# A change to a kernel

A Trainium2 kernel in raw Bass. Each change is traced through the code before it is run; then its result is given, and at the end why.

## The inputs

From the reference program:

~~~python
D_MODEL = 1024
BATCH = 1
SEQ = 512
DEPTH = 2
CHUNK = 64
MEM_LEN = 256
SGU_BLOCK = 128
A_GROUPS = 4
A_WIDTH = D_MODEL // 2
A_GROUP_DIM = A_WIDTH // A_GROUPS
POOL_WINDOWS = (2, 4, 8, 16)
B_WIDTH = D_MODEL // 2
B_GROUP_DIM = B_WIDTH // len(POOL_WINDOWS)
C_WIDTH = D_MODEL
CONV_K = 3
XATTN_HEADS = 4
XATTN_HEAD_DIM = D_MODEL // XATTN_HEADS
D_FF = ((8 * D_MODEL // 3 + 127) // 128) * 128
FFN_CONV_K = 3
LN_EPS = 1e-5
DEEPNORM_ALPHA = (2 * DEPTH) ** 0.25
DEEPNORM_BETA = (8 * DEPTH) ** -0.25
N_EVEN = (DEPTH + 1) // 2
N_ODD = DEPTH // 2
DEPTH_2 = 1
HEAD_DIM = 64
D_RWKV = 512
D_ATT = 512
D_MIX = D_RWKV + D_ATT
N_RWKV_HEADS = D_RWKV // HEAD_DIM
N_ATT_HEADS = D_ATT // HEAD_DIM
LORA_W = 64
LORA_A = 64
N_LEFT_CHUNKS = 8
BAND = (N_LEFT_CHUNKS + 1) * CHUNK
REL_CLIP = 128
N_REL = CHUNK + REL_CLIP
RMS_EPS = 1e-6
GN_EPS = 64e-5
D_SHIFT = 4 * D_RWKV + LORA_W + LORA_A
D_IN = D_SHIFT + 4 * D_ATT
_drawn_inputs = setup_inputs
def setup_inputs(seed=0):
    out = dict(first_inputs(seed))
    for name, value in second_inputs(seed + 1).items():
        if name != "x":
            out[name + "_2"] = value
    return out
def setup_inputs(seed=0):
    import zlib
    import numpy as np
    out = dict(_drawn_inputs(seed))
    spreads = {}
    factors = {'sgu_ln_g': 7.416,
     'sgu_ln_b': 8.0,
     'sgu_b': 2.964,
     'ffn_conv_b': 8.0,
     'b_ada_2': 4.616,
     'w2_2': 5.457,
     'k_k_2': 39.01,
     'k_a_2': 6.187,
     'lnx_g_2': 4.535,
     'lnx_b_2': 26.996,
     'q_norm_g_2': 8.0,
     'k_norm_g_2': 8.0,
     'rel_bias_2': 6.832}
    for name, (base, spread) in spreads.items():
        noise = np.random.default_rng([zlib.crc32(name.encode()), seed]).standard_normal(out[name].shape)
        drawn = base * np.exp(spread * noise) if base else spread * noise
        out[name] = jnp.asarray(drawn.astype(out[name].dtype))
    for name, factor in factors.items():
        out[name] = (out[name] * factor).astype(out[name].dtype)
    return out
~~~

## The kernel

This version passes the check below. Parts that the changes do not touch are left out, as marked.

~~~python
from contextlib import ExitStack
import concourse.bass as bass
from concourse import mybir
F = mybir.dt.float32
FR = mybir.dt.float32r
ALU = mybir.AluOpType
ACT = mybir.ActivationFunctionType
AX = mybir.AxisListType
P = 128
D = 1024
T = 512
DFF = 2816
ALPHA = 4.0 ** 0.25
NR = 4
NH = 5
# ... lines 16 to 29 left out
    def up(self, *names):
        self.n += self.step
        for name in names:
            self.values[name] = self.n
        self.latest[self.engine] = (self.sem, self.n)
        return self.sem, self.step
    def at(self, name):
        return self.sem, 1 if self.counted is None else self.counted[name]
class Banks:
# ... lines 39 to 41 left out
    def take(self, name):
        i = self.idle.pop(0)
        self.former[name], self.holder[i], self.place[name] = self.holder.get(i), name, i
        return self.tiles[i]
    def back(self, *names):
        self.idle += [self.place[name] for name in names]
    def tile(self, name):
        return self.tiles[self.place[name]]
    def vacant(self, name):
        old = self.former[name]
        if old is None or self.counted is None:
            return []
        return [self.counted[old]]
    def empties(self, name, sig, *events):
        got = sig.up(*events)
        self.values[name] = (sig.sem, sig.n)
        return got
def build(nc, I, out):
    with ExitStack() as ctx:
# ... lines 61 to 70 left out
        SCR = sb("SCR", [P, 3136])
        CST = sb("CST", [P, 144])
        VEC = sb("VEC", [P, 384])
        SM = sb("SM", [P, 256])
        with ExitStack() as operands:
            XH, XL = [operands.enter_context(nc.sbuf_tensor(name, [P, 8, T], FR)) for name in ("XH", "XL")]
# ... lines 77 to 88 left out
        d_tok = [nc.dram_tensor(f"token_sums{l}", (11, P, 768), F, kind="Internal").ap() for l in range(2)]
# ... lines 90 to 95 left out
        for engines in (None, nc):
            latest, sigs = {}, {}
            def sig(name, engine, step=1):
                if name not in sigs:
                    sigs[name] = Sig(semaphore(name), step, engine, latest, counted and counted[0][name])
                return sigs[name]
# ... lines 102 to 115 left out
def programs(nc, I, out, sig, ps, latest, XR, XH, XL, RAW, WH, WL, VH, VL, MH, ML, GB, BIG, BIGR, LATE, LATER, LAST, SCR, SCRR, CST,
# ... lines 117 to 123 left out
    def big(off, n, a=None):
        v = BIG[:, off:off + n]
        return v if a is None else v.rearrange("p (a b) -> p a b", a=a)
# ... lines 127 to 131 left out
    vcol, rows_of = {}, {}
    for name, n in VEC_ROWS:
        vcol[name] = sum(k for _, k in VEC_ROWS[:len(vcol)])
    def vec(name, j=0):
        return VEC[:, vcol[name] + j:vcol[name] + j + 1]
    chunks, first = [], {}
    def w_cols(w, k0, pieces):
        v = w[k0:k0 + 256, :].rearrange("(k p) n -> p k n", p=P)
        at, got = 0, []
# ... lines 141 to 143 left out
        chunks.append((got, at, None))
    def w_block(stage, w, c0, n=512, rows=1024):
        first[stage] = len(chunks)
        for k in range(0, rows, 256):
            w_cols(w, k, [(c0, n)])
    def w_columns(stage, w, c0, n, wide=128):
        first[stage] = len(chunks)
        for c in range(c0, c0 + n, wide):
            for r in range(0, 1024, 131072 // wide):
                chunks.append(([(None, wide, w[r:r + 131072 // wide, c:c + wide].rearrange("(k p) n -> p k n", p=P))], 512, None))
    def w_keys(l, *parts):
        for n in parts:
            w_columns(("kvk", l, n), I["xa_wkv"][l], 128 * n, 128)
    def w_values(l, *parts):
# ... lines 158 to 164 stand in the diff
        first["ffn", l] = len(chunks)
        w = I["ffn_w_down"][l]
        for name, k in FAST:
            if name == "a":
                chunks.append(([((0, 1), 512, w[128 * k:128 * k + 128, 0:512].unsqueeze(1)),
# ... lines 170 to 178 stand in the diff
    w_keys(0, 0, 1, 2, 3, 4, 5, 6)
    for l in range(2):
        if l == 0:
            for b, c0 in enumerate((512, 1024, 0)):
# ... lines 183 to 187 left out
        else:
            w_keys(1, 2)
            for b, c0 in enumerate((1024, 2048, 1536, 2560, 0, 512)):
# ... lines 191 to 222 left out
    n_in2, n_out2 = first["in2", "k"], first["out2", 0]
# ... lines 224 to 234 left out
    w_hi, w_lo = sig("w_hi", "A"), sig("w_lo", "V")
    gemm, turn = sig("gemm", "PE"), sig("turn", "PE")
    x_hi, x_lo = sig("x_hi", "A"), sig("x_lo", "V")
    cst_in, vec_in = sig("cst_in", "dma", 16), sig("vec_in", "dma", 16)
    mem_in = [sig(f"mem_in{q}", "dma", 16) for q in range(2)]
    x_in = [sig(f"x_in{t}", "dma", 16) for t in range(4)]
    gb_in, mixw_in = sig("gb_in", "dma", 16), sig("mixw_in", "dma", 16)
    rel_in, rel_out, early_in = [sig(n, "dma", 16) for n in ("rel_in", "rel_out", "early_in")]
    ada_in = [sig(f"ada_in{i}", "dma", 16) for i in range(4)]
    kv_out = sig("kv_out", "A")
    start_v = sig("start_v", "V")
    ln_v, ln_g = sig("ln_v", "V"), sig("ln_g", "G")
    mix_pe, mix_a, mix_v, mix_g = sig("mix_pe", "PE"), sig("mix_a", "A"), sig("mix_v", "V"), sig("mix_g", "G")
    xa_pe, xa_a, xa_v = sig("xa_pe", "PE"), sig("xa_a", "A"), sig("xa_v", "V")
    ffn_a, ffn_v = sig("ffn_a", "A"), sig("ffn_v", "V")
# ... lines 250 to 256 stand in the diff
        while made["hi"] < min(n, n_chunks):
            i = made["hi"]
            w = chunks[i][1]
            e.wait_ge(*w_in[raw_of[i]].at(i))
            if before(half_of, i) is not None:
                e.wait_ge(*gemm.at(("used", before(half_of, i))))
            if half_of[i] > 2 and i >= n_out2:
                e.wait_ge(*x_lo.at(("y2", 7)))
            e.activation(halves_of(i)[0][:, :, 0:w], raw(i)[:, :, 0:w], ACT.Copy).then_inc(*w_hi.up(i))
            made["hi"] += 1
    def lo_to(e, n):
        while made["lo"] < min(n, n_chunks):
            i = made["lo"]
            w = chunks[i][1]
            wh, wl = halves_of(i)
            e.wait_ge(*w_hi.at(i))
            e.tensor_tensor(wl[:, :, 0:w], raw(i)[:, :, 0:w], wh[:, :, 0:w].bitcast(F),
                            ALU.subtract).then_inc(*w_lo.up(i))
            made["lo"] += 1
    def load_to(e, n):
        while made["w"] < min(n, n_chunks):
            i = made["w"]
            if before(raw_of, i) is not None:
                e.wait_ge(*w_lo.at(before(raw_of, i)))
# ... lines 281 to 297 left out
    def gemm_t(e, stage, nm, ntok=T, side=None, ready=None, order=(0, 1, 2, 3)):
        i0 = first[stage]
        bs = [ps.take((stage, m)) for m in range(nm)]
        for c in range(4):
            i = i0 + c
            wh, wl = halves_of(i)
            e.wait_ge(*w_lo.at(i))
            for m in range(nm):
# ... lines 306 to 308 left out
                for k in range(2):
                    kt = 2 * c + k
                    if ready and m == 0:
                        e.wait_ge(*ready(kt))
# ... lines 313 to 315 left out
                    if kt == 7:
                        r.then_inc(*gemm.up((stage, m), *[("used", i)] * (m == nm - 1)))
                    elif m == nm - 1 and k == 1:
                        r.then_inc(*gemm.up(("used", i)))
# ... lines 320 to 324 left out
    def gemm_c(e, stage, nm, side=None, per=2, each=iter(())):
        for m in range(nm):
# ... lines 327 to 329 left out
            e.wait_ge(*w_lo.at(i))
            for w in ps.vacant((stage, m)):
                e.wait_ge(*w)
            for kt in range(8):
                r = mm3(e, b[:, :], wh[:, kt, :], wl[:, kt, :], XH[:, kt, :], XL[:, kt, :], kt == 0, kt == 7)
                if kt == 7:
                    r.then_inc(*gemm.up((stage, m), ("used", i)))
# ... lines 337 to 340 left out
    def keys_pe(e, l, *parts, ready=None):
        for n in parts:
# ... lines 343 to 345 left out
            e.wait_ge(*w_lo.at(i))
            for w in ps.vacant(("kvk", l, n)):
                e.wait_ge(*w)
            for kt in range(8):
                if ready:
                    e.wait_ge(*ready(kt))
                r = mm3(e, b[:, 0:256], wh[:, kt, :], wl[:, kt, :], MH[:, kt, :], ML[:, kt, :], kt == 0, kt == 7)
            r.then_inc(*gemm.up(("kvk", l, n), ("used", i)))
            ps.back(("kvk", l, n))
    def values_pe(e, l, n):
        bs = [ps.take(("kvv", l, n, t)) for t in range(2)]
        for c in range(2):
            i = first["kvv", l, n] + c
            wh, wl = [columns(w, 256) for w in halves_of(i)]
            e.wait_ge(*w_lo.at(i))
            for t in range(2):
# ... lines 362 to 368 left out
                if c:
                    r.then_inc(*gemm.up(("kvv", l, n, t), *[("used", i)] * t))
                elif t:
                    r.then_inc(*gemm.up(("used", i)))
# ... lines 373 to 385 left out
    def gemm_late(e, stage, nm, turned, order=(0, 1, 2, 3), fill=None):
        i0 = first[stage]
        bs = [ps.take((stage, m)) for m in range(nm)]
        for half in range(2):
            if half and fill:
                fill()
            e.wait_ge(*x_lo.at((turned, 2 * half + 1, 1)))
            cs = slice(256 * half, 256 * half + 256)
            for c in range(4):
                i = i0 + c
                wh, wl = halves_of(i)
                if half == 0:
                    e.wait_ge(*w_lo.at(i))
                for m in range(nm):
# ... lines 400 to 402 left out
                    for k in range(2):
# ... lines 404 to 407 left out
                        if half and kt == 7:
                            r.then_inc(*gemm.up((stage, m), *[("used", i)] * (m == nm - 1)))
                        elif half and m == nm - 1 and k == 1:
                            r.then_inc(*gemm.up(("used", i)))
                if half == 0 and c in (0, 2):
                    t = 2 + c // 2
                    e.wait_ge(*ln_v.at((turned, t)))
                    turn_pe(e, turned, t)
        ps.back(*[(stage, m) for m in order])
    def gemm_n(e, stage, xs, nc4, nt=4, final=None, ready=None, side=None):
        i0 = first[stage]
        bs = [ps.take((stage, t)) for t in range(nt)]
        cut = nc4 - 4 if final else nc4
        def part(c, t):
            i = i0 + c
            wh, wl = halves_of(i)
            if t == 0:
                e.wait_ge(*w_lo.at(i))
            if c == 0:
                for w in ps.vacant((stage, t)):
                    e.wait_ge(*w)
            for k in range(2):
                kt = 2 * c + k
                if ready and t == 0:
                    e.wait_ge(*ready(kt))
                xh, xl = xs(kt, t)
                r = mm3(e, bs[t][:, :], xh, xl, wh[:, k, :], wl[:, k, :], kt == 0, kt == 2 * nc4 - 1)
            if c == nc4 - 1:
                r.then_inc(*gemm.up((stage, t), *[("used", i)] * (t == nt - 1)))
            elif t == nt - 1:
                r.then_inc(*gemm.up(("used", i)))
# ... lines 439 to 467 left out
    def turn_dve(e, n, t, hi=XH, lo=XL, halves=(0, 1)):
        for q in halves:
            e.wait_ge(*x_hi.at((n, t, q)))
            e.tensor_tensor(lo[:, 4 * q:4 * q + 4, 128 * t:128 * t + 128], k4(ps.tile((n, t, q))[:, :]),
                            hi[:, 4 * q:4 * q + 4, 128 * t:128 * t + 128].bitcast(F),
                            ALU.subtract).then_inc(*ps.empties((n, t, q), x_lo, (n, t, q)))
# ... lines 474 to 484 left out
        keys_pe(e, 0, 0, ready=lambda kt: x_lo.at(("mem", 1, kt // 4)))
# ... lines 486 to 523 left out
    def start_dve(e):
# ... lines 525 to 538 left out
        e.tensor_copy(VEC[:, :], ps.tile("vec")[:, 0:384]).then_inc(*ps.empties("vec", start_v, "vec"))
        e.wait_ge(*c_a.at("tanh"))
        e.tensor_scalar(ca, ca, 0.5, 0.5, ALU.mult, ALU.add).then_inc(*start_v.up("half"))
        e.wait_ge(*start_v.at("half"))
# ... lines 543 to 546 left out
    def vec_rows():
        def wide(v):
            return v.rearrange("a (m c) -> (a m) c", c=P)
        at = {
            "fcw0": I["ffn_conv_w"][0].rearrange("k (m c) -> (k m) c", c=P),
            "fcw1": I["ffn_conv_w"][1].rearrange("k (m c) -> (k m) c", c=P),
            "ccw": I["c_conv_w"][0].rearrange("k (m c) -> (k m) c", c=P),
            "fcb0": wide(I["ffn_conv_b"][0:1]), "fcb1": wide(I["ffn_conv_b"][1:2]),
            "rk": I["r_k_2"][0].rearrange("(a b) c -> a (b c)", b=2),
# ... lines 556 to 560 left out
        got = []
# ... lines 562 to 574 left out
    def load_gb(e, name, g, b):
        e.dma_start(GB[:, 0:D], g.partition_broadcast(P)).then_inc(*gb_in.up())
        e.dma_start(GB[:, 1024:1024 + D], b.partition_broadcast(P)).then_inc(*gb_in.up(name))
# ... lines 578 to 595 left out
    def norm_g_dve(e, x, n, t, nstat, g, loaded):
        e.wait_ge(*latest["V"])
        e.bn_aggr(mv[:, t, :], stats[:, t, 0:nstat, :]).then_inc(*ln_v.up((n, t, "aggr")))
        e.wait_ge(*ln_v.at((n, t, "aggr")))
        e.wait_ge(*loaded)
        e.scalar_tensor_tensor(out=x, in0=x, scalar=mv[:, t, 0:1], in1=g, op0=ALU.subtract,
                               op1=ALU.mult).then_inc(*ln_v.up((n, t, "g")))
    def norm_b_dve(e, x, n, t, b):
        e.wait_ge(*ln_v.at((n, t, "g")))
        e.wait_ge(*ln_g.at((n, t)))
        e.scalar_tensor_tensor(out=x, in0=x, scalar=rs[:, t:t + 1], in1=b, op0=ALU.mult,
                               op1=ALU.add).then_inc(*ln_v.up((n, t)))
    def norm_pool(e, n, t):
        e.wait_ge(*ln_v.at((n, t, "aggr")))
# ... lines 610 to 612 left out
    def ln_in_dve(e, stage, j, t):
        o = XR[:, t, 512 * j:512 * j + 512]
        e.wait_ge(*gemm.at((stage, t)))
        e.scalar_tensor_tensor(out=o, in0=o, scalar=ALPHA, in1=ps.tile((stage, t))[:, :], op0=ALU.mult,
                               op1=ALU.add).then_inc(*ps.empties((stage, t), ln_v, (stage, t, "in")))
        e.wait_ge(*ln_v.at((stage, t, "in")))
        e.bn_stats(stats[:, t, j, :], o).then_inc(*ln_v.up((stage, t, "stats")))
    def out_ln_pe(e, n, ready):
        def behind(t):
            e.wait_ge(*ln_v.at((n, t)))
            turn_pe(e, n, t)
# ... lines 624 to 628 left out
    def rows_ln_act(e, n, i):
        turn_act(e, n, 0)
        hi_to(e, i + 1 + NH)
        turn_act(e, n, 1)
        hi_to(e, i + 4 + NH)
# ... lines 634 to 815 left out
    def c_dve(e, turned):
# ... lines 817 to 845 left out
        for j in range(8):
            e.wait_ge(*x_hi.at(("c", j)))
            e.tensor_tensor(XL[:, j, :], cv[:, j, :], XH[:, j, :].bitcast(F), ALU.subtract).then_inc(*x_lo.up(("c", j)))
# ... lines 849 to 911 left out
    def cross_act(e, l, turned):
# ... lines 913 to 922 left out
        e.wait_ge(*x_lo.at(("ab" if l == 0 else "c", 7)))
# ... lines 924 to 976 left out
    def cross_dve(e, l, turned):
# ... lines 978 to 1001 left out
        def values(h):
            for d in range(2):
                e.wait_ge(*x_hi.at(("xa", l, 2 * h + d)))
                e.tensor_tensor(XL[:, 2 * h + d, :], ps.tile(("pv", l, h, d))[:, :], XH[:, 2 * h + d, :].bitcast(F),
                                ALU.subtract).then_inc(*ps.empties(("pv", l, h, d), x_lo, ("xa", l, 2 * h + d)))
# ... lines 1007 to 1030 left out
    mod = SM[:, 148:172]
# ... lines 1032 to 1043 left out
    def ada_step_pe(e):
        def step(nb, k):
            if k == 10:
# ... lines 1047 to 1050 left out
                e.wait_ge(*ada_v.at(("acc", nb, 7)))
# ... lines 1052 to 1057 left out
    def ada_step_dve(e):
        def step(nb, k):
            a = 4 * nb + k // 2
            if k == 0:
# ... lines 1062 to 1067 left out
                e.tensor_scalar(acc, ada[a % 4][:, 0, :], ca[:, 0:1], None, ALU.mult).then_inc(*ada_v.up(("acc", nb, 0)))
            elif k < 8:
                e.wait_ge(*ada_in[a % 4].at(a))
                e.wait_ge(*ada_v.at(("acc", nb, k - 1)))
                e.scalar_tensor_tensor(out=acc, in0=ada[a % 4][:, k % 2, :], scalar=ca[:, k:k + 1], in1=acc, op0=ALU.mult,
                                       op1=ALU.add).then_inc(*ada_v.up(("acc", nb, k)))
            elif k == 11:
                e.wait_ge(*ada_pe.at(nb))
                e.tensor_tensor(mod[:, 4 * nb:4 * nb + 4], VEC[:, vcol["ba"] + 4 * nb:vcol["ba"] + 4 * nb + 4],
                                ps.tile(("ada", nb))[:, 0:4], ALU.add).then_inc(*ps.empties(("ada", nb), ada_v, ("mod", nb)))
        return step
    def ada_load(e, a):
# ... lines 1080 to 1082 left out
        else:
            e.wait_ge(*ada_v.at(("acc", (a - 4) // 4, 2 * (a % 4) + 1)))
        e.dma_start(ada[a % 4], I["w_ada_2"][0][k:k + 256, c:c + 512].rearrange("(k p) n -> p k n", p=P)).then_inc(
            *ada_in[a % 4].up(a))
    hT = big(0, 11264, 22)
# ... lines 1088 to 1120 left out
        j, key = 2 * nb + i, (("up", l, nb), 2 + i)
# ... lines 1122 to 1173 left out
        e.scalar_tensor_tensor(out=c, in0=g[:, 0:512], scalar=vec(f"fcw{l}", j), in1=c, op0=ALU.mult,
                               op1=ALU.add).then_inc(*ffn_v.up(("c", l, j)))
    def gated_dve(e, l, nb, i):
        j = 2 * nb + i
        e.wait_ge(*ffn_a.at(("gelu", l, j)))
# ... lines 1179 to 1186 stand in the diff
    def token_place(l):
        return (late(1536, 512), late(2816, 256)) if l == 0 else (late(5120, 512), late(5632, 256))
    def token_sums(e, l, k):
        pair_of, last = token_place(l)
        s3, s2 = pair_of[:, 0:256], pair_of[:, 256:512]
        a11, a21, a12, a22 = hT[:, k, 0:256], hT[:, k, 256:512], hT[:, 11 + k, 0:256], hT[:, 11 + k, 256:512]
        if k:
            e.wait_ge(*tok_out.at((l, k - 1)))
# ... lines 1195 to 1201 left out
        e.tensor_tensor(a21, a21, a22, ALU.subtract).then_inc(*ffn_v.up(("s1", l, k)))
# ... lines 1203 to 1205 left out
        e.tensor_tensor(last, a12, s2, ALU.add).then_inc(*ffn_v.up(("s", l, k)))
    def token_out(e, l, k):
        pair_of, last = token_place(l)
        e.wait_ge(*ffn_v.at(("s", l, k)))
        e.dma_start(d_tok[l][k][:, 0:512], pair_of).then_inc(*tok_out.up())
# ... lines 1211 to 1218 stand in the diff
        else:
# ... lines 1220 to 1236 stand in the diff
        if n < 2:
            if l:
                return [x[:, 2 * n:2 * n + 2, :].rearrange("p a n -> p (a n)") for x in (MH, ML)]
            return [LATER[:, at:at + 512] for at in ((512, 1024), (2304, 3328))[n]]
        if name == "C":
            w = 256 * pair(q)
            return [BIGR[:, 1024 * q + i * w:1024 * q + i * w + w] for i in range(2)]
        s = RINGED.index(n) % 8
        return XH[:, s, :], XL[:, s, :]
    def item_from(n):
        name, k = ITEMS[n]
# ... lines 1248 to 1266 stand in the diff
            e.wait_ge(*(gemm.at(("kvv", 1, 3, 1)) if l else xa_pe.at(("pv", 0, 3, 1))))
        elif name == "C":
            for a in range(2 * k, 2 * k + pair(k)):
                e.wait_ge(*x_lo.at(("item", l, ITEMS.index(("A", a)))))
        elif RINGED.index(n) < 8:
            e.wait_ge(*gemm.at((("up", l, 10), 3)))
        else:
            e.wait_ge(*gemm.at(("used", first["ffn", l] + item_last(RINGED[RINGED.index(n) - 8]))))
        if name == "A":
# ... lines 1276 to 1282 stand in the diff
    def item_lo(e, l, n):
        e.wait_ge(*x_hi.at(("item", l, n)))
        hi, lo = item_home(l, n)
        e.tensor_tensor(item_view(n, lo), item_from(n), item_view(n, hi).bitcast(F), ALU.subtract).then_inc(
            *x_lo.up(("item", l, n)))
    def sums_pool(e, l, step):
        w = I["ffn_w_down"][l]
        place = {"t2": 0, "t3": 1, "t1": 2, "t4": 3}
        def part(name, g):
            return d_sum[l][6 * g:6 + 5 * g, :, place[name], :].rearrange("k p n -> p k n")
        def block(r, c, g):
            return w[1408 * r + 768 * g:1408 * r + 768 + 640 * g, 512 * c:512 * c + 512].rearrange("(k p) n -> p k n", p=P)
        def copied(name, g, src):
            e.dma_start(part(name, g), src).then_inc(*sum_in[name][g].up((l, "copy")))
        def added(name, g, src):
            e.wait_ge(*sum_in[name][g].at((l, "copy")))
            e.dma_start(part(name, g), src, accum_op=ALU.add).then_inc(*sum_in[name][g].up(l))
        for g in range(2):
            if step == 0:
                copied("t1", g, block(0, 1, g))
                copied("t3", g, block(0, 1, g))
            if step == 1:
                added("t1", g, block(0, 0, g))
                added("t3", g, block(1, 1, g))
            if step == 2:
                e.wait_ge(*sum_in["t3"][g].at(l))
                copied("t2", g, part("t3", g))
            if step == 3:
                added("t2", g, block(0, 0, g))
            if step == 4:
                e.wait_ge(*sum_in["t2"][g].at(l))
                copied("t4", g, part("t2", g))
            if step == 5:
                added("t4", g, block(1, 0, g))
# ... lines 1317 to 1330 stand in the diff
        if l == 0:
            values_pe(e, 1, 0)
        ps.back((("up", l, 10), 0), (("up", l, 10), 1))
        def operand(m, at):
            hi, lo = item_home(l, m)
            return hi[:, at:at + 128], lo[:, at:at + 128]
        def ready(m):
            e.wait_ge(*x_lo.at(("item", l, m)))
        def product(key, m, at, i, k, start, stop):
            wh, wl = halves_of(i)
            xh, xl = operand(m, at)
            return mm3(e, ps.tile(key)[:, :], xh, xl, wh[:, k, :], wl[:, k, :], start, stop)
        for s, (name, k) in enumerate(ITEMS[0:22]):
            e.wait_ge(*w_lo.at(i0 + s))
            ready(s)
            of = ((1, 0), (5, 256)) if name == "A" else ((6, 256), (7, 0))
            for half, (p, at) in enumerate(of):
                for u in range(2):
                    key = ("down", l, p, u)
                    if k == 0:
                        ps.take(key)
                        for w in ps.vacant(key):
                            e.wait_ge(*w)
                    r = product(key, s, at + 128 * u, i0 + s, half, k == 0, k == 10)
                    names = [key] * (k == 10) + [("used", i0 + s)] * (half and u)
                    if names:
# ... lines 1357 to 1411 stand in the diff
        item_hi(e, l, 4)
        if l == 0:
# ... lines 1414 to 1420 stand in the diff
                    e.activation(U[u], ps.tile(("down", l, 1, u))[:, :], ACT.Copy).then_inc(
                        *ps.empties(("down", l, 1, u), dn_a, ("u", l, u)))
# ... lines 1423 to 1444 stand in the diff
        def x(t, j):
            return XR[:, t, 512 * j:512 * j + 512]
        def stats_of(t, j):
            e.bn_stats(stats[:, t, j, :], x(t, j)).then_inc(*ln_v.up((n, t, j, "stats")))
        def scaled(t, j, src):
            return e.scalar_tensor_tensor(out=x(t, j), in0=x(t, j), scalar=ALPHA, in1=src, op0=ALU.mult, op1=ALU.add)
        def add(p, t, j):
            key = ("down", l, p, t % 2)
            e.tensor_tensor(x(t, j), x(t, j), ps.tile(key)[:, :], ALU.add).then_inc(*ps.empties(key, ln_v, (n, t, j)))
            e.wait_ge(*ln_v.at((n, t, j)))
# ... lines 1455 to 1464 stand in the diff
                stats_of(t, 1)
            else:
                e.wait_ge(*gemm.at(("down", l, 4, u)))
                e.wait_ge(*ln_v.at((n, "x21", u)))
                add(4, t, 0)
                stats_of(t, 0)
            norm_g_dve(e, XR[:, t, :], n, t, 2, GB[:, 0:1024], gb_in.at(n))
        def row_end(t):
# ... lines 1473 to 1479 stand in the diff
                    scaled(u, 0, U[u]).then_inc(*ln_v.up((n, "x11", u)))
                if s == 21:
                    e.wait_ge(*gemm.at(("down", l, 6, u)))
# ... lines 1483 to 1510 stand in the diff
            if s == 5:
# ... lines 1512 to 1541 stand in the diff
    def square_act(e, t):
        e.wait_ge(*ln_v.at((("ffn", 1), t)))
        if t:
            e.wait_ge(*rms_a.at(("sq", t - 1)))
        e.activation(SCR[:, 0:1024], XR[:, t, :], ACT.Square, accum_out=ss[:, t:t + 1]).then_inc(*rms_a.up(("sq", t)))
    def xn_act(e, t):
        e.wait_ge(*rms_g.at(t))
        e.activation(xn[:, t, :], XR[:, t, :], ACT.Copy, scale=rq[:, t:t + 1]).then_inc(*rms_a.up(("xn", t)))
    def rms_pool(e, t):
        e.wait_ge(*rms_a.at(("sq", t)))
        e.tensor_scalar(ss[:, t:t + 1], ss[:, t:t + 1], 1.0 / D, 1e-6, ALU.mult, ALU.add).then_inc(*rms_g.up(("ms", t)))
        e.wait_ge(*rms_g.at(("ms", t)))
        e.tensor_tensor(rq[:, t:t + 1], ss[:, t:t + 1], nhalf[:, 0:1], ALU.pow).then_inc(*rms_g.up(t))
    def early_pool(e):
        e.wait_ge(*gemm.at(("used", first["ffn", 1] + 3)))
        e.dma_start(w2a2[0:64, :], I["w2_2"][0]).then_inc(*early_in.up())
        e.dma_start(w2a2[64:128, :], I["a2_2"][0]).then_inc(*early_in.up())
        e.wait_ge(*rel_out.at("rel"))
        e.dma_start(L[3].rearrange("p (h k) -> p h k", h=8),
                    bass.AP(tensor=d_rel.tensor, offset=0, ap=[[1, 128], [384, 8], [1, 256]])).then_inc(*early_in.up())
        e.dma_start(exch, I["cstd"]).then_inc(*early_in.up("early"))
    B = [big(2048 * i, 2048) for i in range(6)]
# ... lines 1564 to 1568 left out
    h_pe, h_a, h_v = sig("h_pe", "PE"), sig("h_a", "A"), sig("h_v", "V")
    p2_pe, p2_a, p2_v, p2_g = sig("p2_pe", "PE"), sig("p2_a", "A"), sig("p2_v", "V"), sig("p2_g", "G")
    at_pe, at_a, at_v, at_g = sig("at_pe", "PE"), sig("at_a", "A"), sig("at_v", "V"), sig("at_g", "G")
    spx, spg, spb = sig("spill_x", "dma", 16), sig("spill_g", "dma", 16), sig("spill_b", "dma", 16)
# ... lines 1573 to 1607 left out
    def bias_dve(e, m):
        e.wait_ge(*p2_pe.at(("bias", m)))
        e.tensor_copy(VH[3 + m // 2][:, m % 2, :], ps.tile(("bias", m))[:, :]).then_inc(
            *ps.empties(("bias", m), p2_v, ("bias", m)))
    def h_rows_act(e):
        e.dma_start(d_x, XR[:, :, :].rearrange("p a b -> p (a b)")).then_inc(*spx.up("x"))
        e.wait_ge(*rms_v.at("s1"))
        for k in range(8):
            h = hs[k % 4]
            if k % 2:
                e.wait_ge(*h_pe.at(k))
                if k >= 4:
                    e.wait_ge(*x_lo.at(("h2", k - 4)))
                e.activation(h, ps.tile(("h", k))[:, :], ACT.Identity, scale=s1[:, k:k + 1], bias=mod[:, k:k + 1]).then_inc(
# ... lines 1622 to 1626 left out
    def h_rows_dve(e):
        def low(k):
            e.wait_ge(*x_hi.at(("h2", k)))
            e.tensor_tensor(XL[:, k, :], hs[k % 4], XH[:, k, :].bitcast(F), ALU.subtract).then_inc(*x_lo.up(("h2", k)))
        e.wait_ge(*rel_out.at("rel"))
        e.wait_ge(*rms_v.at("s1"))
        e.wait_ge(*rms_a.at(("xn", 3)))
        for k in range(8):
            if k % 2 == 0:
                e.wait_ge(*h_pe.at(k))
                if k >= 4:
                    e.wait_ge(*x_lo.at(("h2", k - 4)))
# ... lines 1639 to 1715 left out
    def att_turns(scores, normed, turned, values):
        ready = []
        for n in range(0, 38, 2):
            for j in ready:
                values(j)
            ready = []
# ... lines 1722 to 1846 left out
        j, key = MU[name] + m, (("in2", name), m)
# ... lines 1848 to 1854 left out
        o, key = HOME[name][m][:, 1:512], (("in2", name), m)
# ... lines 1856 to 1925 left out
        key = (("in2", name), t)
# ... lines 1927 to 2220 left out
    def b3(key, at=0, n=4):
# ... lines 2222 to 2495 left out
    def normed_act(e, t):
        for n in range(8):
# ... lines 2498 to 2500 left out
            if n == 7:
                e.wait_ge(*nm_pe.at(t))
                for m in range(4):
                    o = NV[t][:, 128 * m:128 * m + 128]
                    i = ps.tile(("yt", t))[:, 128 * m:128 * m + 128]
                    got = ps.empties(("yt", t), nm_a, ("yt", t)) if m == 3 else nm_a.up()
                    e.activation(o, i, ACT.Identity, scale=vec("lxg", m), bias=vec("lxb", m)).then_inc(*got)
# ... lines 2508 to 2571 left out
    def closing_dve(e):
        e.wait_ge(*st_pe.at(("y", 7)))
        e.memset(ones, 1.0).then_inc(*o_v.up())
        for n in range(12):
            if n < 2:
                for k in range(4 * n, 4 * n + 4):
                    e.tensor_scalar(dg[:, k, :], ident, mod[:, 16 + k:17 + k], None, ALU.mult).then_inc(*o_v.up(("dg", k)))
# ... lines 2579 to 2593 left out
    def split_dve(e, t):
        e.wait_ge(*x_hi.at(("yr", t)))
        e.tensor_tensor(XL[:, 0:4, 128 * t:128 * t + 128], v4(NV[t]), XH[:, 0:4, 128 * t:128 * t + 128].bitcast(F),
                        ALU.subtract).then_inc(*x_lo.up(("yr", t)))
# ... lines 2598 to 2600 left out
    def half_dve(e, m):
        e.wait_ge(*x_hi.at(("y2", 4 + m)))
        e.tensor_tensor(XL[:, 4 + m, :], sga[m], XH[:, 4 + m, :].bitcast(F), ALU.subtract).then_inc(*x_lo.up(("y2", 4 + m)))
# ... lines 2604 to 2608 left out
        key, cs = (("out2", j), t), slice(512 * j, 512 * j + 512)
# ... lines 2610 to 2697 left out
    def out_part_pe(e, t, c):
# ... lines 2699 to 2701 left out
        if c == 0:
            for w in ps.vacant((("out2", 0), t)):
                e.wait_ge(*w)
            e.wait_ge(*x_lo.at(("yr", t)))
        if c >= 2:
            e.wait_ge(*x_lo.at(("y2", 2 * c + 1)))
        if t == 0:
            e.wait_ge(*w_lo.at(i))
# ... lines 2710 to 2713 left out
        if c == 3:
            r.then_inc(*gemm.up((("out2", 0), t), *[("used", i)] * (t == 3)))
            ps.back((("out2", 0), t))
        elif t == 3:
            r.then_inc(*gemm.up(("used", i)))
# ... lines 2719 to 2746 left out
    def scalar(e):
# ... lines 2748 to 2750 left out
        for l in range(2):
# ... lines 2752 to 2755 left out
            out_ln_act(e, ("xa", l))
            up_act(e, l, ("xa", l))
# ... lines 2758 to 2760 left out
    def gpsimd(e):
        e.memset(one, 1.0).then_inc(*ada_g.up("one"))
        start_pool(e)
        ab_pool(e)
        for l in range(2):
            for name, after, g, b in (("mix", "xa", "ln_xa_g", "ln_xa_b"), ("xa", "ffn", "ln_ffn_g", "ln_ffn_b"),
# ... lines 2767 to 2776 stand in the diff
                    early_pool(e)
                for t in range(4):
                    norm_pool(e, (name, l), t)
                    if (name, l) == ("ffn", 1):
                        rms_pool(e, t)
                k = l + (after == "mix")
                if k < 2:
# ... lines 2784 to 2794 stand in the diff
        start_sync(e)
        load_to(e, first["up", 1, 0] + ahead)
        for a in range(4):
            ada_load(e, a)
        slot = 0
        for nb in range(1, 11):
            for c in range(4):
                for half in range(2):
# ... lines 2803 to 2853 left out
    arrays, I = {}, {}
# ... lines 2855 to 2859 left out
        I[name] = nc.dram_tensor(name, a.shape, _mybir.dt.from_np(a.dtype), kind="ExternalInput").ap()
# ... lines 2861 to 2864 left out
~~~

## The check

Each version is built for the chip and then run in the instruction-level simulator with its race detector on. The run must end, and the outputs must be finite and agree with the reference within bounds. A version can fail by a data race, a semaphore race, a deadlock, NaN or inf, wrong values, a read of memory that it has not written, or a refusal by the build. The simulator fills memory that was never written with NaN and refuses most reads of bytes that still belong to an earlier tile. The race detector takes semaphore waits and drains, with what follows from them, as order. Queue order serves between TensorE's matmuls and transposes, except in the row-tile case below; on another engine it does not order a compute instruction's write after an earlier compute instruction's read, whatever the distance. It also counts as data races, when nothing orders them, two engines on one PSUM bank and 32-partition quadrant, reads included; two matmuls from different row tiles of one tiling mode into one bank and quadrant; and two Pool instructions in which different Q7 cores both read or both write the same 16 partitions, the cores being counted from each operand's start partition. A wait on an engine's compute instruction covers its earlier compute instructions. Most reads of SBUF or PSUM bytes last written under another tensor's name are refused, padding included.

## Change 1, to the kernel above

~~~diff
--- before.py
+++ after.py
@@ -158,7 +158,7 @@
         for n in parts:
             w_columns(("kvv", l, n), I["xa_wkv"][l], 1024 + 256 * n, 256, 256)
     FAST = [(name, q + i) for q in range(0, 11, 2) for name in "ab" for i in range(min(2, 11 - q))]
-    FAST += [("c", k) for k in range(11)] + [("e", q) for q in range(6)]
+    FAST += [(name, q) for name in "cde" for q in range(6)]
     def pair(q):
         return min(2, 11 - 2 * q)
     def w_fast(l):
@@ -170,9 +170,10 @@
                                 ((1, 2), 512, d_sum[l][k][:, 2:3, :])], 512, ("t1", l, k)))
             if name == "b":
                 chunks.append(([((0, 2), 512, d_sum[l][k][:, 0:2, :])], 512, ("t3", l, k)))
-            if name == "c":
-                chunks.append(([((0, 2), 512, w[1408 + 128 * k:1536 + 128 * k, :].rearrange("p (k n) -> p k n", k=2))],
-                               512, None))
+            if name in "cd":
+                c = 512 * "cd".index(name)
+                chunks.append(([((0, pair(k)), 512, w[1408 + 256 * k:1408 + 256 * k + 128 * pair(k), c:c + 512].rearrange(
+                    "(k p) n -> p k n", p=P))], 512, None))
             if name == "e":
                 v = d_sum[l][2 * k:2 * k + pair(k)]
                 chunks.append(([((0, pair(k)), 512, v[:, :, 3, :].rearrange("k p n -> p k n"))], 512, ("t4", l, 2 * k + pair(k) - 1)))
@@ -250,7 +251,7 @@
     ada_pe, ada_v, ada_g = sig("ada_pe", "PE"), sig("ada_v", "V"), sig("ada_g", "G")
     c_a = sig("c_act", "A")
     sum_in = {name: [sig(f"sum_{name}{g}", "dma", 16) for g in range(2)] for name in ("t1", "t2", "t3", "t4")}
-    tok_out, tok_in = sig("tok_out", "dma", 16), [sig(f"tok_in{i}", "dma", 16) for i in range(2)]
+    tok_out, tok_in = sig("tok_out", "dma", 16), [sig(f"tok_in{i}", "dma", 16) for i in range(3)]
     dn_a = sig("dn_a", "A")
     made = {"hi": 0, "lo": 0, "w": 0}
     def hi_to(e, n):
@@ -1179,8 +1180,8 @@
         e.tensor_tensor(hT[:, j, :], gc[i], ps.tile((("up", l, nb), i))[:, :], ALU.mult).then_inc(
             *ps.empties((("up", l, nb), i), ffn_v, ("h", l, j)))
     ITEMS = [(name.upper(), k) for name, k in FAST if name in "ab"]
-    ITEMS += [(name, q) for q in range(6) for name in "CD"] + [("E", q) for q in range(6)]
-    ring = [big(11264 + 512 * i, 512) for i in range(2)]
+    ITEMS += [(name, q) for name in "CDE" for q in range(6)]
+    ring = [big(11264, 512), big(11776, 512), SCR[:, 2064:2576]]
     LOADED = [("B", k) for k in range(11)] + [("D", q) for q in range(6)]
     U = [SCR[:, 1028 + 512 * u:1540 + 512 * u] for u in range(2)]
     Y = [SCR[:, 512 * u:512 * u + 512] for u in range(2)]
@@ -1211,8 +1212,8 @@
         e.dma_start(d_tok[l][k][:, 512:768], last).then_inc(*tok_out.up((l, k)))
     def token_in(e, l, i):
         name, k = LOADED[i]
-        if i >= 2:
-            e.wait_ge(*x_lo.at(("item", l, ITEMS.index(LOADED[i - 2]))))
+        if i >= 3:
+            e.wait_ge(*x_lo.at(("item", l, ITEMS.index(LOADED[i - 3]))))
         elif l == 0:
             e.wait_ge(*rel_out.at("rel"))
             e.wait_ge(*xa_pe.at(("pv", 0, 3, 1)))
@@ -1220,17 +1221,14 @@
             e.wait_ge(*xa_pe.at(("pv", 1, 3, 1)))
         if name == "B":
             e.wait_ge(*tok_out.at((l, k)))
-            e.dma_start(ring[i % 2], d_tok[l][k][:, 0:512]).then_inc(*tok_in[i % 2].up((l, i)))
+            e.dma_start(ring[i % 3], d_tok[l][k][:, 0:512]).then_inc(*tok_in[i % 3].up((l, i)))
         else:
             e.wait_ge(*tok_out.at((l, 10)))
-            e.dma_start(ring[i % 2][:, 0:256 * pair(k)].rearrange("p (k n) -> p k n", n=256),
+            e.dma_start(ring[i % 3][:, 0:256 * pair(k)].rearrange("p (k n) -> p k n", n=256),
                         d_tok[l][2 * k:2 * k + pair(k), :, 512:768].rearrange("k p n -> p k n")).then_inc(
-                *tok_in[i % 2].up((l, i)))
+                *tok_in[i % 3].up((l, i)))
     def item_last(n):
-        name, q = ITEMS[n]
-        if name in "AB":
-            return n
-        return 22 + min(2 * q + 1, 10) if name in "CD" else 33 + q
+        return n if n < 22 else {"D": 28, "E": 34}[ITEMS[n][0]] + ITEMS[n][1]
     RINGED = [n for kind in ("AB", "D", "E") for n in range(2, 40) if ITEMS[n][0] in kind]
     def item_home(l, n):
         name, q = ITEMS[n]
@@ -1248,19 +1246,17 @@
         if name == "A":
             return hT[:, k, :]
         if name == "B":
-            return ring[k % 2]
+            return ring[k % 3]
         if name == "C":
             return hT[:, 11 + 2 * k:11 + 2 * k + pair(k), 0:256]
         if name == "D":
-            return ring[(11 + k) % 2][:, 0:256 * pair(k)].rearrange("p (k n) -> p k n", n=256)
-        return hT[:, 11 + 2 * k:11 + 2 * k + pair(k), 256:512].rearrange("p k (u n) -> p k u n", u=2)
+            return ring[(11 + k) % 3][:, 0:256 * pair(k)].rearrange("p (k n) -> p k n", n=256)
+        return hT[:, 11 + 2 * k:11 + 2 * k + pair(k), 256:512]
     def item_view(n, x):
         name, k = ITEMS[n]
         if name in "AB":
             return x
-        if name in "CD":
-            return x[:, 0:256 * pair(k)].rearrange("p (k n) -> p k n", n=256)
-        return x.rearrange("p (u k n) -> p k u n", u=2, k=2)[:, 0:pair(k), :, :]
+        return x[:, 0:256 * pair(k)].rearrange("p (k n) -> p k n", n=256)
     def item_hi(e, l, n):
         name, k = ITEMS[n]
         if n < 2:
@@ -1276,7 +1272,7 @@
             e.wait_ge(*ffn_v.at(("s1", l, k)))
         elif name in "BD":
             i = LOADED.index((name, k))
-            e.wait_ge(*tok_in[i % 2].at((l, i)))
+            e.wait_ge(*tok_in[i % 3].at((l, i)))
         else:
             e.wait_ge(*ffn_v.at(("h", l, 10 + 2 * k + pair(k))))
         e.activation(item_view(n, item_home(l, n)[0]), item_from(n), ACT.Copy).then_inc(*x_hi.up(("item", l, n)))
@@ -1317,14 +1313,14 @@
     def tokens_pool(e, l):
         for k in range(9):
             token_out(e, l, k)
-            if k > 1 and k < 4:
-                token_in(e, l, k - 2)
+            if 2 < k < 6:
+                token_in(e, l, k - 3)
     def down_pool(e, l):
-        for i in range(2, 17):
+        for i in range(3, 17):
             token_in(e, l, i)
-            if i == 3:
+            if i == 6:
                 token_out(e, l, 9)
-            if i == 7:
+            if i == 8:
                 token_out(e, l, 10)
     def down_pe(e, l):
         n, i0 = ("ffn", l), first["ffn", l]
@@ -1357,55 +1353,43 @@
                         r.then_inc(*gemm.up(*names))
             if k == 10:
                 ps.back(*[("down", l, p, u) for p, _ in of for u in range(2)])
-        for k in range(11):
-            i, mc = i0 + 22 + k, 22 + 2 * (k // 2)
-            e.wait_ge(*w_lo.at(i))
-            for half, p in enumerate((2, 3)):
-                if k % 2 == 0:
-                    ready(mc + half)
-                for u in range(2):
-                    key = ("down", l, p, u)
-                    if k == 0:
-                        ps.take(key)
-                        for w in ps.vacant(key):
-                            e.wait_ge(*w)
-                    r = product(key, mc + half, 256 * (k % 2) + 128 * u, i, half, k == 0, k == 10)
-                    names = [key] * (k == 10) + [("used", i)] * (half and u)
-                    if names:
-                        r.then_inc(*gemm.up(*names))
-        ps.back(*[("down", l, p, u) for p in (2, 3) for u in range(2)])
-        def last(q, u):
-            i, m = i0 + 33 + q, 34 + q
+        def part(name, q, u):
+            i, m, key = i0 + FAST.index((name, q)), ITEMS.index((name.upper(), q)), ("down", l, {"c": 2, "d": 3, "e": 4}[name], u)
             if u == 0:
                 e.wait_ge(*w_lo.at(i))
                 ready(m)
+            if q == 0:
+                ps.take(key)
+                for w in ps.vacant(key):
+                    e.wait_ge(*w)
             for k in range(pair(q)):
-                r = product(("down", l, 4, u), m, 256 * u + 128 * k, i, k, (q, k) == (0, 0), (q, k) == (5, 0))
-            names = [("down", l, 4, u)] * (q == 5) + [("used", i)] * u
+                r = product(key, m, 256 * k + 128 * u, i, k, (q, k) == (0, 0), q == 5)
+            names = [key] * (q == 5) + [("used", i)] * u
             if names:
                 r.then_inc(*gemm.up(*names))
         def behind(t):
             if l == 0:
                 e.wait_ge(*ln_v.at((n, t)))
                 turn_pe(e, n, t)
-        for u in range(2):
-            ps.take(("down", l, 4, u))
-            for w in ps.vacant(("down", l, 4, u)):
-                e.wait_ge(*w)
-        for q in range(2):
+        for q in range(6):
             for u in range(2):
-                last(q, u)
-        for u in range(2):
-            for q in range(2, 6):
-                last(q, u)
-                if (u, q) in ((0, 5), (1, 3)):
-                    behind(u)
-        ps.back(*[("down", l, 4, u) for u in range(2)])
+                part("c", q, u)
+        ps.back(("down", l, 2, 0), ("down", l, 2, 1))
+        for name in "de":
+            for q in range(2):
+                for u in range(2):
+                    part(name, q, u)
+            for u in range(2):
+                for q in range(2, 6):
+                    part(name, q, u)
+                    if name == "e" and (u, q) in ((0, 5), (1, 3)):
+                        behind(u)
+        ps.back(*[("down", l, p, u) for p in (3, 4) for u in range(2)])
     def items_at(s):
         got = [s + 8] if s < 14 else []
         got += [ITEMS.index(("C", q)) for q, at in enumerate((2, 6, 10, 13, 16, 18)) if at == s]
-        got += [ITEMS.index(("D", q)) for q in range(6) if 14 + q == s]
-        return got + [ITEMS.index(("E", q)) for q, at in enumerate((20, 21, 23, 25, 27, 29)) if at == s]
+        got += [ITEMS.index(("D", q)) for q, at in enumerate((14, 16, 17, 19, 22, 23)) if at == s]
+        return got + [ITEMS.index(("E", q)) for q, at in enumerate((24, 26, 28, 29, 30, 31)) if at == s]
     def down_act(e, l):
         n, i0 = ("ffn", l), first["ffn", l]
         limit = n_in2 if l else n_chunks
@@ -1414,7 +1398,7 @@
             values_act(e, 1, 0)
         for m in (5, 6, 7):
             item_hi(e, l, m)
-        for s in range(33):
+        for s in range(34):
             if s == 20:
                 for u in range(2):
                     e.wait_ge(*gemm.at(("down", l, 1, u)))
@@ -1423,22 +1407,19 @@
             hi_to(e, min(i0 + s + 1 + NH, limit))
             for m in items_at(s):
                 item_hi(e, l, m)
-        hi_to(e, min(i0 + 35 + NH, limit))
         if l == 0:
-            rows_ln_act(e, n, i0 + 35)
+            hi_to(e, i0 + 36 + NH)
+            rows_ln_act(e, n, i0 + 36)
             return
-        for t in range(2):
+        for t in range(3):
             square_act(e, t)
             xn_act(e, t)
-        square_act(e, 2)
-        hi_to(e, n_in2 + 1)
-        xn_act(e, 2)
         bias_act(e, 0)
         bias_act(e, 1)
+        square_act(e, 3)
         hi_to(e, n_in2 + 2)
-        square_act(e, 3)
+        xn_act(e, 3)
         hi_to(e, n_in2 + 3)
-        xn_act(e, 3)
     def down_dve(e, l):
         n, i0 = ("ffn", l), first["ffn", l]
         limit = n_in2 if l else n_chunks
@@ -1455,10 +1436,6 @@
         def row(t):
             u = t % 2
             if t < 2:
-                e.wait_ge(*gemm.at(("down", l, 2, u)))
-                e.wait_ge(*ln_v.at((n, "x11", u)))
-                add(2, t, 0)
-                stats_of(t, 0)
                 e.wait_ge(*gemm.at(("down", l, 3, u)))
                 e.wait_ge(*ln_v.at((n, "x12", u)))
                 add(3, t, 1)
@@ -1473,7 +1450,7 @@
             norm_b_dve(e, XR[:, t, :], n, t, GB[:, 1024:2048])
         for m in (4, 5, 6, 7):
             item_lo(e, l, m)
-        for s in range(33):
+        for s in range(34):
             for u in range(2):
                 if s == 20:
                     e.wait_ge(*dn_a.at(("u", l, u)))
@@ -1483,28 +1460,41 @@
                     e.wait_ge(*ln_v.at((n, "x11", u)))
                     e.tensor_tensor(U[u], U[u], ps.tile(("down", l, 6, u))[:, :], ALU.add).then_inc(
                         *ps.empties(("down", l, 6, u), ln_v, (n, "sum", u)))
+                if s == 22:
                     e.wait_ge(*ln_v.at((n, "sum", u)))
                     e.wait_ge(*gemm.at(("down", l, 5, u)))
                     e.tensor_tensor(Y[u], ps.tile(("down", l, 5, u))[:, :], U[u], ALU.subtract).then_inc(
                         *ps.empties(("down", l, 5, u), ln_v, (n, "y", u)))
-                if s == 22:
-                    e.wait_ge(*gemm.at(("down", l, 7, u)))
-                    scaled(2 + u, 0, ps.tile(("down", l, 7, u))[:, :]).then_inc(*ln_v.up((n, "ax21", u)))
                 if s == 23:
                     e.wait_ge(*ln_v.at((n, "y", u)))
                     scaled(u, 1, Y[u]).then_inc(*ln_v.up((n, "x12", u)))
                 if s == 24:
+                    e.wait_ge(*gemm.at(("down", l, 7, u)))
+                    scaled(2 + u, 0, ps.tile(("down", l, 7, u))[:, :]).then_inc(*ln_v.up((n, "ax21", u)))
+                if s == 25:
                     scaled(2 + u, 1, Y[u]).then_inc(*ln_v.up((n, "ax22", u)))
-                if s == 25:
+                if s == 26:
                     e.wait_ge(*ln_v.at((n, "ax22", u)))
                     e.tensor_tensor(x(2 + u, 1), x(2 + u, 1), ps.tile(("down", l, 7, u))[:, :], ALU.subtract).then_inc(
                         *ps.empties(("down", l, 7, u), ln_v, (n, "x22", u)))
-                if s == 26:
+                if s == 27:
                     e.wait_ge(*ln_v.at((n, "ax21", u)))
                     e.tensor_tensor(x(2 + u, 0), x(2 + u, 0), U[u], ALU.add).then_inc(*ln_v.up((n, "x21", u)))
                 if s == 28:
+                    e.wait_ge(*gemm.at(("down", l, 2, u)))
+                    add(2, u, 0)
+                    stats_of(u, 0)
+                if s == 29:
                     e.wait_ge(*ln_v.at((n, "x22", u)))
                     stats_of(2 + u, 1)
+            if s == 30:
+                row(0)
+            if s == 31:
+                row_end(0)
+            if s == 32:
+                row(1)
+            if s == 33:
+                row_end(1)
             lo_to(e, min(i0 + s + 1 + NH, limit))
             if s == 1:
                 token_sums(e, l, 9)
@@ -1512,30 +1502,29 @@
                 token_sums(e, l, 10)
             for m in items_at(s):
                 item_lo(e, l, m)
-        for t in range(4):
-            if l == 0 and t == 2:
-                turn_dve(e, n, 0)
-            if l == 0 and t == 3:
-                lo_to(e, i0 + 36 + NH)
-            row(t)
-            if l == 0 and t == 2:
-                turn_dve(e, n, 1)
-            if l == 0 and t == 3:
-                lo_to(e, i0 + 37 + NH)
-            row_end(t)
-            if t < 2:
-                lo_to(e, min(i0 + 34 + t + NH, limit))
-            if l and t == 0:
-                e.wait_ge(*ada_v.at(("mod", 5)))
-                e.scalar_tensor_tensor(out=s1, in0=mod[:, 8:16], scalar=1.0, in1=VEC[:, vcol["ng"]:vcol["ng"] + 8],
-                                       op0=ALU.add, op1=ALU.mult).then_inc(*rms_v.up("s1"))
-        if l == 0:
-            lo_to(e, i0 + 38 + NH)
+        if l:
+            e.wait_ge(*ada_v.at(("mod", 5)))
+            e.scalar_tensor_tensor(out=s1, in0=mod[:, 8:16], scalar=1.0, in1=VEC[:, vcol["ng"]:vcol["ng"] + 8],
+                                   op0=ALU.add, op1=ALU.mult).then_inc(*rms_v.up("s1"))
+            for t in range(2, 4):
+                row(t)
+                if t == 3:
+                    bias_dve(e, 2)
+                row_end(t)
+            bias_dve(e, 3)
+            e.wait_ge(*rms_g.at(3))
+            lo_to(e, n_in2 + 1)
             return
-        bias_dve(e, 2)
-        bias_dve(e, 3)
-        e.wait_ge(*rms_g.at(3))
-        lo_to(e, n_in2 + 1)
+        lo_to(e, i0 + 36 + NH)
+        turn_dve(e, n, 0)
+        row(2)
+        turn_dve(e, n, 1)
+        lo_to(e, i0 + 37 + NH)
+        row_end(2)
+        row(3)
+        lo_to(e, i0 + 38 + NH)
+        row_end(3)
+        lo_to(e, i0 + 39 + NH)
     s1, ss, rq = SM[:, 172:180], SM[:, 180:184], SM[:, 184:188]
     xn = big(0, 4096, 4)
     rms_a, rms_v, rms_g = sig("rms_a", "A"), sig("rms_v", "V"), sig("rms_g", "G")
@@ -2767,10 +2756,16 @@
                                       ("ffn", "mix", "ln_mix_g", "ln_mix_b")):
                 if name == "mix":
                     sums_pool(e, l, 1)
+                    if l:
+                        sums_pool(e, l, 2)
                 if name == "xa":
-                    sums_pool(e, l, 3)
+                    sums_pool(e, l, 3 + l)
+                    if l:
+                        sums_pool(e, l, 5)
                 if name == "ffn":
-                    sums_pool(e, l, 5)
+                    if l == 0:
+                        sums_pool(e, 0, 5)
+                        sums_pool(e, 1, 0)
                     tokens_pool(e, l)
                     down_pool(e, l)
                 if (name, l) == ("ffn", 1):
@@ -2784,11 +2779,9 @@
                     e.wait_ge(*ln_v.at(((name, l), 3)))
                     load_gb(e, (after, k), I[g][k], I[b][k])
                 if name == "mix":
-                    sums_pool(e, l, 2)
-                if name == "xa":
+                    sums_pool(e, l, 2 + l)
+                if name == "xa" and l == 0:
                     sums_pool(e, l, 4)
-                if (name, l) == ("ffn", 0):
-                    sums_pool(e, 1, 0)
         second_pool(e)
     def sync(e):
         ahead = NH + NR
~~~

### Trace

1. The hunks in order.
   - `FAST`: c and d each become 6 pair chunks, one per column half, and e keeps 6.
   - `w_fast`: "c" and "d" load `pair(k)` row blocks of one 512-wide half.
   - `tok_in`: three semaphores.
   - `ITEMS`: C, D, E in blocks. `ring`: third slot `SCR[:, 2064:2576]`.
   - `token_in`, `item_from`, `item_hi`: modulus 3 and lag 3.
   - `item_last`: new chunk numbers. `item_view`: E takes the C/D layout.
   - `tokens_pool`, `down_pool`: loads 0 to 2, then 3 to 16, with moved stores 9 and 10.
   - `down_pe`: `part`, with banks for products 2, 3, 4. `items_at`: new steps.
   - `down_act`: 34 steps, and the hi tail only for l = 0.
   - `down_dve`: 34 steps, with rows 0 and 1 moved inside; tail rewritten.
   - `gpsimd`: `sums_pool` steps moved.

2. Chunk and item counts. The old count was 22 + 11 + 6 = 39 chunks; the new one is 22 + 6 + 6 + 6 = 40, offsets 0 to 39 from `i0`. Items stay 22 + 18 = 40. C starts at 22, D at 28, E at 34; chunks c, d, e start at the same offsets. `item_last` gives D q = 28 + q and E q = 34 + q, which agrees.

3. Do the c and d products still pair the right operands? Old chunk k held row block k with both halves, half 0 with C and half 1 with D. New c chunk q holds rows from 1408 + 256q, columns 0:512; d holds columns 512:1024. `product(key, m, 256 * k + 128 * u, i, k, ...)` takes row block k of the pair and token block u. For q = 5, `pair` is 1, so k = 0 only and `stop` is q == 5 there. For E the layout moved from (u k n) to (k n), and the operand offset moved from 256u + 128k to 256k + 128u. Earlier pairs also pass stop False, so only the last product closes the group.

4. Is the third ring slot clear of neighbours? `U` ends at 1540 + 512 = 2052 and `Y` at 1024, so 2064:2576 misses both and fits in 3136. Slot 2 is first loaded by `token_in(l, 2)` when k = 5 in `tokens_pool`, while the up stage still runs. Which SCR columns the up stage uses is left out, so nothing is concluded there. Reuse is covered: load i waits for `x_lo` of item `LOADED[i - 3]`, and that subtract itself waited for the hi copy, so both readers are done.

5. Do the Pool stores come before the loads that need them? `tokens_pool` stores 0 to 8, `down_pool` stores 9 after load 6 and 10 after load 8. Load 9 needs store 9, load 10 needs store 10, and loads 11 to 16 need store 10. All follow.

6. Item ring waits. `RINGED` holds 20 AB items, 6 D and 6 E. D q waits for the use of chunk 14 + q; its steps are 14, 16, 17, 19, 22, 23, each at or past that chunk. E q waits for chunks 20, 21, 28, 29, 30, 31 at steps 24, 26, 28, 29, 30, 31. Chunk 30 is released only after u = 0 has run through d5, which needs chunk 33; ScalarE made that at step 28 and VectorE subtracts it at step 28 too. No circle here.

7. PSUM banks. After `b10` the idle order is the banks of 1, 5, 6, 7. Product 2 takes those of 1 (emptied at step 20), 3 those of 5 (step 22), 4 those of 6 (step 21). `behind` then finds the banks of 7 and 2 idle, emptied at steps 26 and 28. Each emptying needs only finished products, so no bank wait blocks.

8. `sums_pool`. For l = 1 step 0 is issued at the ffn stage of layer 0; steps 1, 2, then 3, then 4, 5 follow in order, each `added` waiting for its copy, and 2 and 4 waiting for the finished sum. Order is kept.

9. Removed tail hunks: who makes the last weight chunk, offset 39? `hi_to(e, n)` makes chunks below n. In the loop the bound is `min(i0 + s + 1 + NH, limit)` with `NH = 5`; the last trip s = 33 gives i0 + 39, so offsets up to 38 are made. The removed line `hi_to(e, min(i0 + 35 + NH, limit))` served both layers. The replacement, `hi_to(e, i0 + 36 + NH)`, stands under `if l == 0`. So layer 0 reaches offset 40.

10. Layer 1 on ScalarE. After the loop come `square_act` and `xn_act` for t = 0, 1, 2, then the two `bias_act`, `square_act(e, 3)`, and only then `hi_to(e, n_in2 + 2)`. `square_act` and `xn_act` as printed make no chunk. `square_act(e, 2)` waits on `ln_v.at((("ffn", 1), 2))`. Its body precedes offset 39 in program order.

11. Layer 1 on VectorE. The loop's `lo_to` also stops at i0 + 39. The tail under `if l:` runs `s1`, then `row(2)`; its first line for t >= 2 is `e.wait_ge(*gemm.at(("down", l, 4, u)))` with u = 0. The next `lo_to` is `lo_to(e, n_in2 + 1)`, after row 3. The removed `lo_to(e, min(i0 + 34 + t + NH, limit))` would reach i0 + 40 exclusive at t = 1 with the new `limit`; nothing replaces that here.

12. Layer 1 on TensorE. `("down", 1, 4, 0)` is signalled by `part("e", 5, 0)`, which first does `e.wait_ge(*w_lo.at(i))` with i = i0 + 39. That increment comes from VectorE behind `row(2)`, which waits for this very product. ScalarE is caught too: `square_act(2)` needs row 2's normalisation, and the hi copy of chunk 39 lies behind it.

13. Could a limit hide this? `limit` is `n_in2` for l = 1; a `min` can only lower the bound of i0 + 39. A semaphore surplus cannot help, since `w_lo` counts one VectorE stream in chunk order. Layer 0 escapes: VectorE calls `lo_to(e, i0 + 36 + NH)` before `turn_dve` and `row(2)`.

14. Weighing. The circle in layer 1 is certain on every schedule: TensorE waits for chunk 39's low half, VectorE waits for the product that needs it, ScalarE waits for VectorE. The unseen SCR use is only a possible earlier race. The forecast is a deadlock.

Verdict before the run: it deadlocks (chance of passing: 4 in 100).

### Result

The version failed with a data race.

~~~text
RaceCondition: Single-core race (core 0)
WRITE(XH) without proper synchronization with prior op READ(XH) which is PE instruction #3314, but this WRITE is only synchronized with PE instructions through #3312.
Prior Instruction I-3830 :  PE Matmult out=[dt.float32@ps6_set:[[512, 128], [1, 512]]] in=[dt.float32r@WL3_set:[[1024, 128], [1, 512]], dt.float32r@XH_set+3200:[[4096, 128], [1, 128]]] start_tensor_calc=False stop_tensor_calc=False tile_size=(128, 128) tile_position=(0, 0) 
Current Instruction I-15615 : ACT Activation wait:S[turn]>=33 out=[dt.float32r@XH_set+2176:[[4096, 128], [512, 4], [1, 128]]] in=[dt.float32@ps5_set:[[512, 128], [1, 512]], 0, 1, 0] func=ActivationFunctionType.Copy  update:S[x_hi]++1
~~~

## Trying a fix

PE #3314 reads XH+3200, slot 6, columns 128:256. That is E4 in layer 0: `RINGED` index 30, k = 0, u = 1. ScalarE writes XH+2176, slots 4 to 7, same columns: row 1's turn. Its wait, turn >= 33, covers PE only through #3312, because `behind(u)` still runs after (1, 3), before `part` 4 and 5 for u = 1. The new E offset `256 * k + 128 * u` set this off; the old layout kept u = 1 at 256:512. Row 1's turn must follow (1, 5). Moving it keeps the change's layout. Separately, steps 9 to 12 hold for layer 1: chunk 39 needs both halves made before the row waits, so the two 36 + NH calls must serve both layers, capped by `limit`.

~~~diff
--- before.py
+++ after.py
@@ -1383,5 +1383,5 @@
                 for q in range(2, 6):
                     part(name, q, u)
-                    if name == "e" and (u, q) in ((0, 5), (1, 3)):
+                    if name == "e" and q == 5:
                         behind(u)
         ps.back(*[("down", l, p, u) for p in (3, 4) for u in range(2)])
@@ -1408,6 +1408,6 @@
             for m in items_at(s):
                 item_hi(e, l, m)
+        hi_to(e, min(i0 + 36 + NH, limit))
         if l == 0:
-            hi_to(e, i0 + 36 + NH)
             rows_ln_act(e, n, i0 + 36)
             return
@@ -1503,4 +1503,5 @@
             for m in items_at(s):
                 item_lo(e, l, m)
+        lo_to(e, min(i0 + 36 + NH, limit))
         if l:
             e.wait_ge(*ada_v.at(("mod", 5)))
@@ -1516,5 +1517,4 @@
             lo_to(e, n_in2 + 1)
             return
-        lo_to(e, i0 + 36 + NH)
         turn_dve(e, n, 0)
         row(2)
~~~

Each turn now follows the last E product that reads its columns, so the turn semaphore covers those reads. Row 0 writes only 0:128, already finished. In layer 1 chunk 39 is made before any row wait; its buffer likely waits for chunk 34, used before the long passes. Layer 0's chunk order stays. The remaining risk is layer 1's tail: `bias_dve(e, 2)` now precedes `row_end(3)`, and its TensorE side is left out. A pass is likelier than not. Chance of passing: 80 in 100.

The patched version failed with a data race.

~~~text
RaceCondition: Single-core race (core 0)
WRITE(SCR) without proper synchronization with prior op READ(SCR) which is PE instruction #6146, but this WRITE is only synchronized with PE instructions through #6121. The current op is SDMA packets on SWDGE queue 0 (qPoolDynamic) engines 0,1,2,3,4,5,6,7,8,9,10,11,12,13,14,15 (#125 on engine 0).
Prior Instruction I-7006 :  PE Matmult wait:S[ada_v]>=44 out=[dt.float32@ps1_set:[[512, 128], [1, 1]]] in=[dt.float32@SM_set+56:[[256, 128], [1, 1]], dt.float32@SCR_set+2056:[[3136, 128], [1, 128]]] start_tensor_calc=True stop_tensor_calc=True tile_size=(128, 128) tile_position=(0, 0) 
[cut]
~~~

### A second try, on top of the first

The first race is gone, and a later one shows. PE #6146 reads SCR+2056, 128 columns; the writer's wait covers PE only through #6121. `ada_v` advances nine times per block, eight `acc` and one `mod`, so 44 is `("acc", 4, 7)`: the matmuls of ada block 4 read `acc`, likely SCR 2056:2568. The writer's row is cut; it is a Pool DMA, likely `token_in(e, 1, 2)` into the new slot `SCR[:, 2064:2576]`, issued at k = 5 of `tokens_pool` during layer 1's up stage. Step 4 left those columns open. That load should wait for `("mod", 5)`, which follows the last use of `acc`. At k = 5 the wait could hold back stores that `token_sums` on VectorE needs, so layer 1's load 2 moves behind store 8, into `down_pool`.

~~~diff
--- before.py
+++ after.py
@@ -1220,4 +1220,6 @@
         else:
             e.wait_ge(*xa_pe.at(("pv", 1, 3, 1)))
+            if i == 2:
+                e.wait_ge(*ada_v.at(("mod", 5)))
         if name == "B":
             e.wait_ge(*tok_out.at((l, k)))
@@ -1314,8 +1316,8 @@
         for k in range(9):
             token_out(e, l, k)
-            if 2 < k < 6:
+            if 2 < k < 6 - l:
                 token_in(e, l, k - 3)
     def down_pool(e, l):
-        for i in range(3, 17):
+        for i in range(3 - l, 17):
             token_in(e, l, i)
             if i == 6:
~~~

`("mod", 5)` waits for `ada_pe` of block 5, so it follows every matmul on `acc` and every VectorE write there. Stores 0 to 8 are issued before the wait, and stores 9 and 10 keep their places. The risk is a circle if block 5 ends only after `item_lo` of B2, though the ada steps likely finish within the up stage. Layer 1's unseen tail order is the other risk. A pass is more likely than not. Chance of passing: 79 in 100.

The patched version passed the check.

The run confirms both race repairs in the simulator; the patched version was not run on a chip. They cure the overwrites, but row 1's turn no longer runs amid the E products, and layer 1's load 2 starts behind store 8. The first try said that chunk 39 is made before any row wait. That is not so: rows 0 and 1 wait inside the loop, and the calls for chunk 39 precede only the waits of rows 2 and 3, which is enough, since rows 0 and 1 wait for products that do not read it. That `acc` fills SCR 2056:2568 rests on left-out lines, and that load 2 was the writer is inferred, because that row of the message is cut. The chunk 39 calls were not tested alone.

## Why change 1 failed

The check takes a wait that covers the earlier read as the order a write needs; a TensorE count taken before the last products does not cover them. Before the change, the `(u k n)` packing of E protected the interleaved turns: rows 0 and 1 touched only columns of u = 0, already multiplied.

The same rule decides the second race. Both ring slots then lay in `BIG`, so no token load wrote into SCR. The third slot shares columns with what the ada matmuls read, and a load into it needs a wait that follows those matmuls. `("mod", 5)` supplies it, because that add waits for `ada_pe` of the block.

Layer 1's missing chunk is a matter of a producer in program order: its low half must not stand behind a wait for the product that reads it. The removed calls had made the last chunk in time.

A chip can be harmed too: the Trainium skill says that unsynchronised engines on the same memory are a real hazard.

The trace in hindsight. Steps 3 and 7 missed the first race. Step 3 noted that the operand offset "moved from 256u + 128k to 256k + 128u" and checked only that the products pair correctly. Step 7 met `behind` but asked only about banks. Neither step compared the columns a turn writes with those `part` still reads.

Step 4 checked the new slot against `U` and `Y` and left the up stage open. That gap held the second race, in layer 1, and step 14 called it "only a possible earlier race". It did come before the forecast deadlock.

Steps 9 to 12 hold: the last bound in layer 1 is i0 + 39, and `row(2)` waits for the product that needs that chunk. No run showed the deadlock, since both races come earlier, and the patched version makes the chunk before `row(2)` waits. Step 14 ranked it first although step 12 had placed it in the later layer.

To carry over. When a change reorders blocks inside a buffer, or adds a slot to a shared one, compare the exact columns written with those whose reads the writer's waits do not yet cover, at each interleaving point and in each layer, besides checking that reader and writer agree on the layout.
